# A change to a kernel

A Trainium2 kernel in raw Bass. Each change is traced through the code before it is run; then its result is given, and at the end why.

## The inputs

From the reference program:

~~~python
D_MODEL = 1024
BATCH = 1
SEQ = 128
DEPTH = 2
DEC_BATCH = 1
DEC_SEQ = 512
PAST_LEN = 128
GRID_W = 64
N_HEADS = 16
N_KV_HEADS = 4
HEAD_DIM = D_MODEL // N_HEADS
AXIS_DIM = HEAD_DIM // 2
ROPE_THETA = 10000.0
Q_BLOCK = 128
N_ATTN_LAYERS = (DEPTH + 1) // 2
N_CONV_LAYERS = DEPTH // 2
CONV_W = 3
PEER_HEADS = 8
N_KEYS = 128
N_EXPERTS = N_KEYS * N_KEYS
D_KEY = 256
D_KEY_HALF = D_KEY // 2
PEER_TOPK = 16
TOK_BLOCK = 128
N_MOD = 6
EPS = 1e-6
kernel_name = "hybrid_dit_gqa_shortconv_peer_step"
_drawn_inputs = setup_inputs
def setup_inputs(seed: int = 0) -> dict:
    key = jax.random.key(seed)
    ks = jax.random.split(key, 24)
    f32 = jnp.float32
    D = D_MODEL
    nrm = lambda k, shape, s: jax.random.normal(k, shape, f32) * s
    qkv_cols = (N_HEADS + 2 * N_KV_HEADS) * HEAD_DIM
    return {
        "x_prompt": nrm(ks[0], (BATCH, SEQ, D), 1.0),
        "x_sample": nrm(ks[1], (DEC_BATCH, DEC_SEQ, D), 1.0),
        "cache_k": nrm(ks[2], (DEC_BATCH, N_ATTN_LAYERS, PAST_LEN, N_KV_HEADS, HEAD_DIM), 1.0),
        "cache_v": nrm(ks[3], (DEC_BATCH, N_ATTN_LAYERS, PAST_LEN, N_KV_HEADS, HEAD_DIM), 1.0),
        "c": nrm(ks[4], (DEC_BATCH, D), 1.0),
        "c_ctx": nrm(ks[5], (D,), 1.0),
        "w_ada": nrm(ks[6], (DEPTH, D, N_MOD * D), 0.5 * D ** -0.5),
        "b_ada": nrm(ks[7], (DEPTH, N_MOD * D), 0.02),
        "norm_mix": 1.0 + nrm(ks[8], (DEPTH, D), 0.02),
        "norm_ffn": 1.0 + nrm(ks[9], (DEPTH, D), 0.02),
        "norm_final": 1.0 + nrm(ks[10], (D,), 0.02),
        "w_qkv": nrm(ks[11], (N_ATTN_LAYERS, D, qkv_cols), D ** -0.5),
        "q_gain": 1.0 + nrm(ks[12], (N_ATTN_LAYERS, HEAD_DIM), 0.02),
        "k_gain": 1.0 + nrm(ks[13], (N_ATTN_LAYERS, HEAD_DIM), 0.02),
        "w_o": nrm(ks[14], (N_ATTN_LAYERS, N_HEADS * HEAD_DIM, D), (N_HEADS * HEAD_DIM) ** -0.5),
        "w_bcx": nrm(ks[15], (N_CONV_LAYERS, D, 3 * D), D ** -0.5),
        "conv_w": nrm(ks[16], (N_CONV_LAYERS, CONV_W, D), CONV_W ** -0.5),
        "conv_b": nrm(ks[17], (N_CONV_LAYERS, D), 0.02),
        "w_conv_out": nrm(ks[18], (N_CONV_LAYERS, D, D), D ** -0.5),
        "w_pq": nrm(ks[19], (DEPTH, D, PEER_HEADS * D_KEY), D ** -0.5),
        "sub_keys": nrm(ks[20], (DEPTH, PEER_HEADS, 2, N_KEYS, D_KEY_HALF), D_KEY_HALF ** -0.5),
        "u_exp": nrm(ks[21], (DEPTH, N_EXPERTS, D), D ** -0.5),
        "v_exp": nrm(ks[22], (DEPTH, N_EXPERTS, D), PEER_HEADS ** -0.5),
    }
def setup_inputs(seed=0):
    import zlib
    import numpy as np
    out = dict(_drawn_inputs(seed))
    spreads = {}
    factors = {'cache_k': 5.233,
     'cache_v': 4.45,
     'norm_mix': 2.99,
     'norm_ffn': 4.348,
     'norm_final': 8.329,
     'q_gain': 8.0,
     'k_gain': 2.833,
     'conv_b': 27.588}
    for name, (base, spread) in spreads.items():
        noise = np.random.default_rng([zlib.crc32(name.encode()), seed]).standard_normal(out[name].shape)
        drawn = base * np.exp(spread * noise) if base else spread * noise
        out[name] = __import__('jax').numpy.asarray(drawn.astype(out[name].dtype))
    for name, factor in factors.items():
        out[name] = (out[name] * factor).astype(out[name].dtype)
    return out
~~~

## The kernel

This version passes the check below. Parts that the changes do not touch are left out, as marked.

~~~python
import math
import numpy as np
import concourse.bass as bass
from concourse import mybir
P = 128
ALU = mybir.AluOpType
ACT = mybir.ActivationFunctionType
F32 = mybir.dt.float32
F32R = mybir.dt.float32r
U32 = mybir.dt.uint32
AX_X = mybir.AxisListType.X
D = 1024
DJ = D // P
NS = 512
NP = 128
NT = NS + NP
TT = NT // P
DEPTH = 2
HEADS, KVH, HD = 16, 4, 64
GRID_W = 64
PH, NKEY, TOPK = 8, 128, 16
HC = PH * 2
PICKS = PH * TOPK
EPS = 1e-6
LOWEST = -3.0e38
RAW = 4
NB_E = NKEY
TG = 64
N_ADA, N_QKV, N_WO, N_PQ, N_BCX, N_CO = 48, 12, 8, 16, 24, 8
STREAM = [("ada", N_ADA), ("qkv", N_QKV), ("wo", N_WO), ("pq", N_PQ), ("ada1", N_ADA), ("dense0", 2 * NB_E),
          ("bcx", N_BCX), ("co", N_CO), ("pq1", N_PQ), ("dense1", 2 * NB_E)]
RAW_AT, SPLIT_AT, PROJ_AT = {}, {}, {}
_raw = _split = _proj = 0
for _name, _n in STREAM:
    RAW_AT[_name], SPLIT_AT[_name], PROJ_AT[_name] = _raw, _split, _proj
# ... lines 36 to 38 left out
RING = 4
C_MEAN, C_HEAD, C_SWAP, C_ID, C_IOTA, C_COS, C_SIN = 0, 128, 256, 384, 512, 640, 1152
C_ALL = 1664
def hybrid_step(nc, xT, cond, consts, wstream, bada, gains, hgain, convp, kcache, vcache, subk,
                u_exp, v_exp, u_blocks, v_blocks, g_dram, yT, k_new, v_new):
    off = [16512]
    def sb(name, shape, dt, at=None):
        size = int(np.prod(shape[1:])) * 4
        if at is None:
            at = off[0]
            off[0] += size
        return nc.alloc_sbuf_tensor_at(name, shape, dt, offset=at), at
    X, _ = sb("X", [P, DJ, NT], F32)
    H, at_H = sb("H", [P, DJ, NT], F32)
    HH, at_HH = sb("HH", [P, DJ, NT], F32R)
    HL, _ = sb("HL", [P, DJ, NT], F32R)
    BIG, at_BIG = sb("BIG", [P, HC, NT], F32)
    RW, at_RW = sb("RW", [P, RAW, DJ, P], F32)
    SH, _ = sb("SH", [P, 2, DJ, P], F32R)
    SL, _ = sb("SL", [P, 2, DJ, P], F32R)
    SK, _ = sb("SK", [P, HC, NKEY], F32)
    CO, _ = sb("CO", [P, C_ALL], F32)
    CAND, at_CAND = sb("CAND", [P, PH, TOPK, TOPK], F32)
    WK, at_WK = sb("WK", [P, HC, NKEY], F32)
    HTOK, _ = sb("HTOK", [P, D], F32)
    ACC, _ = sb("ACC", [P, D], F32)
    small, _ = sb("small", [P, 768], F32)
    at_small = [off[0] - 3072]
    def tiny(name, n, dt=F32, shape=None):
        t, _ = sb(name, shape or [P, n], dt, at=at_small[0])
        at_small[0] += 32 * -(-n // 8)
        return t
    CS = tiny("CS", 16, shape=[P, DJ, 2])
    M = tiny("M", 192, shape=[P, DEPTH, N_ADA, 2])
    GS = tiny("GS", 64, shape=[P, DEPTH, 2, DJ, 2])
    BA = tiny("BA", 96, shape=[P, DEPTH, N_ADA])
    GN = tiny("GN", 40, shape=[P, 5, DJ])
    HG = tiny("HG", 10)
    CV = tiny("CV", 32, shape=[P, DJ, 4])
    EP = tiny("EP", 1)
    MX = tiny("MX", 2)
    NB = tiny("NB", 2)
    RS = tiny("RS", 2)
    RI = tiny("RI", 2)
    A16 = tiny("A16", 16)
    Z = tiny("Z", 8)
    assert at_small[0] <= off[0]
    V16, _ = sb("V16", [P, HC, TOPK], F32)
    I16, _ = sb("I16", [P, HC, TOPK], U32)
    IF, _ = sb("IF", [P, HC, TOPK], F32)
    TS, _ = sb("TS", [P, PH, TOPK], F32)
    PO, _ = sb("PO", [P, PH, TOPK], U32)
    AB, _ = sb("AB", [P, 2, PICKS], U32)
    ABF, _ = sb("ABF", [P, 2, PICKS], F32)
    I12, _ = sb("I12", [P, 2, PICKS], F32)
    EI, _ = sb("EI", [P, PICKS], U32)
    EIS, _ = sb("EIS", [P, 2, 4], U32)
    G, _ = sb("G", [P, PH, TOPK], F32)
    AA, _ = sb("AA", [P, PICKS], F32)
    WW, _ = sb("WW", [P, PICKS], F32)
    ROWS, _ = sb("ROWS", [P, RING, D], F32, at=at_BIG)
    WH, _ = sb("WH", [P, 4, NS], F32R, at=at_BIG + 16384)
    WL, _ = sb("WL", [P, 4, NS], F32R, at=at_BIG + 24576)
    GB, _ = sb("GB", [P, 4, NS], F32, at=at_BIG + 32768)
    VH, _ = sb("VH", [P, 4, DJ, P], F32R, at=at_H)
    GE, _ = sb("GE", [P, 2, NS], F32, at=at_H + 16384)
    VL, _ = sb("VL", [P, 4, DJ, P], F32R, at=at_CAND)
    PK, _ = sb("PK", [P, 4, 3, P], F32, at=at_H)
    OH, _ = sb("OH", [P, 2, 4, 2, P], F32, at=at_H + 4 * 3 * P * 4)
    GT, _ = sb("GT", [P, NKEY, TG], F32, at=at_RW)
    EQ, _ = sb("EQ", [P, PICKS, TOPK], F32, at=at_WK)
    SQ, _ = sb("SQ", [P, 2, NT], F32, at=at_H)
    RN, _ = sb("RN", [P, 2, NT], F32, at=at_H + 2 * NT * 4)
    TR, _ = sb("TR", [P, 2, NS], F32, at=at_H + 4 * NT * 4)
    QS, _ = sb("QS", [P, NT], F32, at=at_H)
    PR, _ = sb("PR", [P, 2, NT], F32, at=at_H + NT * 4)
    PT, _ = sb("PT", [P, 2, NT], F32, at=at_H + 3 * NT * 4)
    KC, _ = sb("KC", [P, 2, P], F32, at=at_CAND)
    VC, _ = sb("VC", [P, 2 * P], F32, at=at_CAND + 1024)
    GC, _ = sb("GC", [P, NT], F32, at=at_WK)
    UU, _ = sb("UU", [P, NT], F32, at=at_WK + 2560)
    CC, _ = sb("CC", [P, NT], F32, at=at_CAND)
    RR, _ = sb("RR", [P, NT], F32, at=at_CAND + 2560)
    PS = nc.alloc_psum_tensor("PS", [P, 8, 512], F32)
    PSf = PS[:].rearrange("p b n -> p (b n)")
    def ps_pair(par):
        return PSf[:, par * 1024:par * 1024 + NT]
    MEAN, HEADM, SWAP, ID = (CO[:, c:c + P] for c in (C_MEAN, C_HEAD, C_SWAP, C_ID))
    IOTA = CO[:, C_IOTA:C_IOTA + NKEY]
    J16 = IOTA[:, 0:TOPK]
    COS, SIN = CO[:, C_COS:C_COS + NS], CO[:, C_SIN:C_SIN + NS]
    sem = nc.alloc_semaphore
    x_in, small_in, const_in, cache_in = sem("x_in"), sem("small_in"), sem("const_in"), sem("cache_in")
    sk_in = sem("sk_in")
    raw_in = [sem(f"raw_in{k}") for k in range(RAW)]
    raw_used = sem("raw_used")
    hi_done = sem("hi_done")
    proj_done = sem("proj_done")
    evac_done = sem("evac_done")
    eps_done, cs_done, mod_done = sem("eps_done"), sem("cs_done"), sem("mod_done")
    sq_done, var_done, rt_done, xn_done = sem("sq_done"), sem("var_done"), sem("rt_done"), sem("xn_done")
    h_done, hl_done = sem("h_done"), sem("hl_done")
    hsq_done, hvar_done, hrt_done, hq_done, hrot_done, hrope_done = (
        sem(n) for n in ("hsq_done", "hvar_done", "hrt_done", "hq_done", "hrot_done", "hrope_done"))
    q_staged, score_done, nb_done, exp_done, p_done, pt_done, ptc_done, pv_done, o_done = (
        sem(n) for n in ("q_staged", "score_done", "nb_done", "exp_done", "p_done", "pt_done",
                         "ptc_done", "pv_done", "o_done"))
    oh_done = sem("oh_done")
    act_hi, act_lo = sem("act_hi"), sem("act_lo")
    route_ps, route_read = sem("route_ps"), sem("route_read")
    ht_ps, ht_done = sem("ht_ps"), sem("ht_done")
    sm_in, sm_out = sem("sm_in"), sem("sm_out")
    ei_done, stage_done = sem("ei_done"), sem("stage_done")
# ... lines 152 to 155 left out
        sem(n) for n in ("a_done", "g_done", "acc_done", "yt_done", "peer_done"))
# ... lines 157 to 170 left out
    NORMS = [("mod", 0), ("peer", 0), ("mod", 1), ("peer", 1), ("final", 0)]
    def wait_x(eng, n):
        if n == 0:
            eng.wait_ge(x_in, 16)
        elif n in (1, 3):
            last = PROJ_AT["pq"] if n == 1 else PROJ_AT["pq1"]
            eng.wait_ge(evac_done, 2 + last)
        else:
            eng.wait_ge(peer_done, n // 2)
            eng.wait_ge(v_acc, 4 + (n // 2) * (NB_E // 2) * DJ)
# ... lines 181 to 183 left out
    def _(sp):
        sp.dma_start(CO[:], consts).then_inc(const_in, 16)
        sp.dma_start(CS[:], cond).then_inc(small_in, 16)
        sp.dma_start(BA[:], bada).then_inc(small_in, 16)
        sp.dma_start(GN[:], gains).then_inc(small_in, 16)
# ... lines 189 to 191 left out
        def chunk(c, k):
            sp.dma_start(RW[:, k], wstream[bass.ds(c, 1)].rearrange("o p j n -> (o p) j n")).then_inc(raw_in[k], 16)
        for k in range(RAW):
            chunk(k, k)
        def stream(first, last, skip):
            with sp.Fori(first // RAW, last // RAW) as g:
                for k in range(RAW):
                    sp.wait_ge(raw_used, g * RAW + (k + 1 - RAW))
                    chunk(g * RAW + (k - skip), k)
        def experts(l):
# ... lines 202 to 207 left out
            def expert_chunk(src, b, i, r):
                sp.wait_ge(raw_used, i * 8 + (r0 + r + 1 - RAW))
                sp.dma_start(RW[:, r % RAW], src[bass.ds(b, 1)].rearrange("o p j n -> (o p) j n")
                             ).then_inc(raw_in[r % RAW], 16)
            def blocks(i, last=False):
                for k in range(4):
                    if not (last and k == 3):
                        expert_chunk(u_blocks[l], i * 4 + (k + 1), i, 2 * k + 1)
                    expert_chunk(v_blocks[l], i * 4 + k, i, 2 * k + (1 if last and k == 3 else 2))
                    sp.wait_ge(w_done, i * 4 + (l * NB_E + k + 1))
                    sp.dma_start(GB[:, k], g_dram[bass.ds(i * 4 + k, 1)].rearrange("o p t -> (o p) t")
                                 ).then_inc(gb_in[k], 16)
# ... lines 220 to 228 left out
    def _(pool):
        def split_low(name, n):
            s0 = SPLIT_AT[name]
            with pool.Fori(0, n // RAW) as i:
                for k in range(RAW):
                    pool.wait_ge(hi_done, i * RAW + (s0 + k + 1))
                    nc.gpsimd.tensor_tensor(SL[:, k % 2], RW[:, k], SH[:, k % 2].bitcast(F32),
                                            ALU.subtract).then_inc(raw_used, 1)
        def low(dst, r, upper, hi):
            pool.wait_ge(hi_done, hi)
            nc.gpsimd.tensor_tensor(dst, RW[:, r % RAW], upper.bitcast(F32), ALU.subtract).then_inc(raw_used, 1)
        def blocks(l, i, call, last=False):
            s0 = SPLIT_AT[f"dense{l}"]
            for k in range(4):
# ... lines 243 to 248 left out
                for q in (2 * k, 2 * k + 1):
                    pool.wait_ge(row_used, (i - 16 * (call % 2)) * 8 + (n0 + q + 1))
                    pool.sem_inc(rows_asked)
                    nc.gpsimd.indirect_dma_start(
                        ROWS[:, q % RING], None, table,
                        bass.IndirectOffsetOnAxis(ap=EIS[:, k // 2, q % 4:q % 4 + 1], axis=0)).then_inc(row_in[q % RING], 16)
                end = last and k == 3
                if not end:
                    low(SL[:, (k + 1) % 2], 2 * k + 1, SH[:, (k + 1) % 2], i * 8 + (s0 + 2 * k + 2))
                low(VL[:, k], 2 * k + (1 if end else 2), VH[:, k], i * 8 + (s0 + 2 * k + (2 if end else 3)))
        def experts(l):
            pool.wait_ge(ei_done, l + 1)
            pool.wait_ge(pick_done, 4 * (l + 1))
            low(SL[:, 0], 0, SH[:, 0], SPLIT_AT[f"dense{l}"] + 1)
            with pool.Fori(0, 16) as i:
                blocks(l, i, 2 * l)
            with pool.Fori(16, 31) as i:
                blocks(l, i, 2 * l + 1)
            blocks(l, 31, 2 * l + 1, last=True)
        for name, n in (("qkv", N_QKV), ("wo", N_WO), ("pq", N_PQ)):
            split_low(name, n)
        experts(0)
        for name, n in (("bcx", N_BCX), ("co", N_CO), ("pq1", N_PQ)):
            split_low(name, n)
        experts(1)
    @block.tensor
    def _(pe):
        mm = nc.tensor.matmul
        def modulation(name, first=0, end=N_ADA):
            g0 = RAW_AT[name] // RAW
            with pe.Fori(first // RAW, end // RAW) as i:
                for k in range(RAW):
                    pe.wait_ge(raw_in[k], i * 16 + 16 * (g0 + 1))
                    for j in range(DJ):
                        last = mm(PSf[:, bass.ds(i * (2 * RAW) + (6 * 512 + 2 * k), 2)], RW[:, k, j], CS[:, j],
                                  start=(j == 0), stop=(j == DJ - 1))
                    last.then_inc(raw_used, 1)
        def variance(n):
            for j in range(DJ):
                pe.wait_ge(sq_done, n * DJ + j + 1)
                mm(PSf[:, 2048:2048 + NS], MEAN, H[:, j, 0:NS], start=(j == 0), stop=(j == DJ - 1))
                last = mm(PSf[:, 2560:2560 + NP], MEAN, H[:, j, NS:NT], start=(j == 0), stop=(j == DJ - 1))
            last.then_inc(var_done, 1)
        def chunk_product(k):
            for j in range(DJ):
                for n, (w, a) in enumerate(((SH, HH), (SH, HL), (SL, HH))):
                    st, sp_ = (j == 0 and n == 0), (j == DJ - 1 and n == 2)
                    mm(PSf[:, (k % 2) * 1024:(k % 2) * 1024 + NS], w[:, k % 2, j], a[:, j, 0:NS], start=st, stop=sp_)
                    last = mm(PSf[:, (k % 2) * 1024 + NS:(k % 2) * 1024 + NT], w[:, k % 2, j], a[:, j, NS:NT],
                              start=st, stop=sp_)
            return last
        def chunk_product_tokens(k):
            for t in range(TT):
                for j in range(DJ):
                    for n, (w, a) in enumerate(((SH, HH), (SH, HL), (SL, HH))):
                        last = mm(PSf[:, (k % 2) * 1024 + t * P:(k % 2) * 1024 + (t + 1) * P],
                                  a[:, j, t * P:(t + 1) * P], w[:, k % 2, j],
                                  start=(j == 0 and n == 0), stop=(j == DJ - 1 and n == 2))
            return last
        def wait_chunk(s, raw, k):
            pe.wait_ge(raw_used, raw + k + 1)
            pe.wait_ge(evac_done, s + k + 1)
        def project(name, n):
            with pe.Fori(0, n // RAW) as i:
                for k in range(RAW):
                    wait_chunk(i * RAW + PROJ_AT[name], i * RAW + RAW_AT[name], k)
                    chunk_product(k).then_inc(proj_done, 1)
        pe.sem_inc(proj_done, 2)
        pe.sem_inc(gq_done, 2)
        pe.sem_inc(a_prod, 2)
        pe.sem_inc(v_prod, 16)
        pe.wait_ge(const_in, 16)
        pe.wait_ge(cs_done, 1)
        modulation("ada")
        variance(0)
        pe.wait_ge(hl_done, DJ)
        project("qkv", 8)
        for k in range(RAW):
            wait_chunk(PROJ_AT["qkv"] + 8, RAW_AT["qkv"] + 8, k)
            (chunk_product if k < 2 else chunk_product_tokens)(k).then_inc(proj_done, 1)
        for c in range(11):
            if c < 10:
                pe.wait_ge(hsq_done, c + 1)
                mm(PSf[:, (c % 2) * 1024:(c % 2) * 1024 + NS], HEADM, SQ[:, c % 2, 0:NS], start=True, stop=True)
                mm(PSf[:, (c % 2) * 1024 + NS:(c % 2) * 1024 + NT], HEADM, SQ[:, c % 2, NS:NT],
                   start=True, stop=True).then_inc(hvar_done, 1)
            if c > 0:
                pe.wait_ge(hq_done, c)
                if c > 2:
                    pe.wait_ge(hrope_done, c - 2)
                mm(PSf[:, 2048 + ((c - 1) % 2) * 512:2560 + ((c - 1) % 2) * 512], SWAP, BIG[:, c - 1, 0:NS],
                   start=True, stop=True).then_inc(hrot_done, 1)
        pe.wait_ge(hrope_done, 10)
        pe.wait_ge(cache_in, 32)
        for m in range(2):
            with pe.Fori(0, 4) as jj:
                j10 = jj * 10 + 40 * m
                pe.wait_ge(q_staged, jj + (4 * m + 1))
                def scores(u):
# ... lines 348 to 358 left out
                    last.then_inc(score_done, 1)
                def turn(u):
                    pe.wait_ge(p_done, j10 + (u + 1))
                    if u >= 1:
                        pe.wait_ge(ptc_done, j10 + u)
                    for kt in range(5 if u % 5 < 4 else 1):
                        last = nc.tensor.transpose(PSf[:, 2048 + kt * P:2048 + (kt + 1) * P],
                                                   PR[:, u % 2, kt * P:(kt + 1) * P], ID)
                    last.then_inc(pt_done, 1)
# ... lines 368 to 394 left out
        def route_and_gather(l, name):
            variance(2 * l + 1)
            pe.wait_ge(hl_done, DJ * (2 * l + 2))
            project(name, N_PQ)
            pe.wait_ge(sk_in, 16 * (l + 1))
            pe.wait_ge(evac_done, 2 + PROJ_AT[name] + N_PQ)
            tiles = (TT - 1,) + tuple(range(TT - 1))
            def route_scores(r):
                t, n = tiles[r], l * TT + r
                if n > 0:
                    pe.wait_ge(route_read, n)
                for hc in range(HC):
                    last = mm(PSf[:, hc * P:(hc + 1) * P], BIG[:, hc, t * P:(t + 1) * P], SK[:, hc],
                              start=True, stop=True)
                last.then_inc(route_ps, 1)
            def picks(r):
                pe.wait_ge(pick_ready, l * 4 + r)
                pe.wait_ge(ht_done, l + 1)
                if r > 1:
                    pe.wait_ge(pick_done, l * 4 + r - 1)
                for q, src in enumerate((I12[:, 0], I12[:, 1], G[:].rearrange("p h k -> p (h k)"))):
                    last = nc.tensor.transpose(PSf[:, 2048 + q * P:2048 + (q + 1) * P], src, ID)
                last.then_inc(pick_ps, 1)
            def quads(tg):
                q0 = l * (NS // 4) + tg * (TG // 4)
                with pe.Fori(0, TG // 8) as i:
                    for par in range(2):
                        pe.wait_ge(oh_ready, i * 2 + (q0 + par + 1))
                        pe.wait_ge(gt_done, i * 2 + (q0 + par + 1))
                        for q in range(4):
                            last = mm(PSf[:, 3072 + par * 512 + q * P:3072 + par * 512 + (q + 1) * P],
                                      OH[:, par, q, 0], OH[:, par, q, 1], start=True, stop=True)
                        last.then_inc(gq_done, 1)
            route_scores(0)
            for j in range(DJ):
                last = nc.tensor.transpose(PSf[:, 2048 + j * P:2048 + (j + 1) * P], H[:, j, NS:NT], ID)
            last.then_inc(ht_ps, 1)
            if l == 0:
                modulation("ada1", 0, N_ADA // 2)
            route_scores(1)
            if l == 0:
                modulation("ada1", N_ADA // 2, N_ADA)
            route_scores(2)
            picks(1)
            for r in range(2, TT):
                quads(2 * (r - 2))
                if r + 1 < TT:
                    route_scores(r + 1)
                picks(r)
                quads(2 * (r - 2) + 1)
            quads(6)
            quads(7)
            pe.wait_ge(gt_done, 2 + (l + 1) * 128)
            r0 = RAW_AT[f"dense{l}"]
            def u_product(i, k, n):
                if isinstance(i, int) and i == 0 and k == 0:
                    pe.wait_ge(raw_used, r0 + 1)
                else:
                    pe.wait_ge(raw_used, i * 8 + (r0 + 2 * k))
                pe.wait_ge(gelu_done, n + 1)
                for j in range(DJ):
                    for q, (w, a) in enumerate(((SH, HH), (SH, HL), (SL, HH))):
                        last = mm(PSf[:, (k % 2) * 512:(k % 2) * 512 + NS], w[:, k % 2, j], a[:, j, 0:NS],
                                  start=(j == 0 and q == 0), stop=(j == DJ - 1 and q == 2))
                last.then_inc(a_prod, 1)
            def v_product(i, k, n):
                b0 = (k - 2 - k % 2) % 4
                if k % 2 == 0:
                    pe.wait_ge(wl_done, n + 2)
                    end = isinstance(i, int) and i == NB_E // 4
                    pe.wait_ge(raw_used, i * 8 + (r0 + 2 * k + (0 if end else 1)))
                for q in range(4):
                    dj = 4 * (k % 2) + q
# ... lines 468 to 472 left out
                    last.then_inc(v_prod, 1)
            def blocks(i, first=False):
                for k in range(4):
                    n = i * 4 + (l * NB_E + k)
                    u_product(i, k, n)
                    if not (first and k < 2):
                        v_product(i, k, n)
# ... lines 480 to 485 left out
            for j in range(DJ):
                last = nc.tensor.transpose(PSf[:, 3072 + j * P:3072 + (j + 1) * P], ACC[:, j * P:(j + 1) * P], ID)
            last.then_inc(yt_done, 1)
        route_and_gather(0, "pq")
        variance(2)
        pe.wait_ge(hl_done, 3 * DJ)
        project("bcx", N_BCX)
        pe.wait_ge(act_lo, 2)
        project("co", N_CO)
        route_and_gather(1, "pq1")
        variance(4)
    @block.scalar
    def _(act):
        def split_high(name, g, k, s):
            act.wait_ge(raw_in[k], g * 16 + 16)
            act.wait_ge(proj_done, s + 1)
            nc.scalar.copy(SH[:, k % 2], RW[:, k]).then_inc(hi_done, 1)
        def split_all(name, n):
            with act.Fori(0, n // RAW) as i:
                for k in range(RAW):
                    split_high(name, i + RAW_AT[name] // RAW, k, i * RAW + (PROJ_AT[name] + k))
        def norm(n):
            wait_x(act, n)
            for j in range(DJ):
                nc.scalar.square(H[:, j], X[:, j]).then_inc(sq_done, 1)
            act.wait_ge(var_done, n + 1)
            nc.scalar.activation(RR[:], PSf[:, 2048:2048 + NT], ACT.Sqrt, bias=EP[:]).then_inc(rt_done, 1)
            if n == 0:
                act.wait_ge(mod_done, 1)
            if n == 2:
                act.wait_ge(mod_done, 2)
            for j in range(DJ):
                act.wait_ge(xn_done, n * DJ + j + 1)
                if n == 4:
                    nc.scalar.activation(H[:, j], H[:, j], ACT.Copy, scale=GN[:, 4, j:j + 1]).then_inc(y_done, 1)
                    continue
                f = n % 2
                for s, (a, b) in enumerate(((NS, NT), (0, NS))):
                    nc.scalar.activation(H[:, j, a:b], H[:, j, a:b], ACT.Identity,
                                         scale=GS[:, n // 2, f, j, s:s + 1],
                                         bias=M[:, n // 2, 3 * f * DJ + j, s:s + 1])
                act.drain()
                nc.scalar.copy(HH[:, j], H[:, j]).then_inc(h_done, 1)
        act.wait_ge(eps_done, 1)
        act.wait_ge(small_in, 16 * 5)
        nc.scalar.activation(CS[:], CS[:], ACT.Silu).then_inc(cs_done, 1)
        act.dma_start(SK[:], subk[0]).then_inc(sk_in, 16)
        norm(0)
        act.wait_ge(hl_done, DJ)
        act.dma_start(KC[:], kcache).then_inc(cache_in, 16)
        act.dma_start(VC[:], vcache).then_inc(cache_in, 16)
        split_all("qkv", N_QKV)
        act.wait_ge(evac_done, 2 + N_QKV)
        act.dma_start(v_new, BIG[:, 10:12, NS:NT]).then_inc(out_done, 16)
        for c in range(11):
            if c < 10:
                if c >= 2:
                    act.wait_ge(hvar_done, c - 1)
                nc.scalar.square(SQ[:, c % 2], BIG[:, c]).then_inc(hsq_done, 1)
            if c >= 1:
                act.wait_ge(hvar_done, c)
                if c > 2:
                    act.wait_ge(hq_done, c - 2)
                nc.scalar.activation(RN[:, (c - 1) % 2], ps_pair((c - 1) % 2), ACT.Sqrt, bias=EP[:]).then_inc(hrt_done, 1)
        act.wait_ge(hrope_done, 10)
        act.dma_start(k_new, BIG[:, 8:10, NS:NT]).then_inc(out_done, 16)
        for m in range(2):
            with act.Fori(0, 4) as jj:
                j10 = jj * 10 + 40 * m
                nc.scalar.mul(QS[:], BIG[:, bass.ds(jj + 4 * m, 1)].rearrange("p o n -> p (o n)"), HD ** -0.5).then_inc(q_staged, 1)
                for u in range(11):
                    if u < 10:
# ... lines 558 to 562 left out
                    if u >= 1:
# ... lines 564 to 566 left out
                        if v >= 2:
                            act.wait_ge(pv_done, j10 + (v - 1))
                        nc.scalar.copy(PT[:, v % 2, 0:w], PSf[:, 2048:2048 + w]).then_inc(ptc_done, 1)
                act.wait_ge(pv_done, j10 + 10)
                nc.scalar.copy(HH[:, bass.ds(jj + 4 * m, 1)].rearrange("p o n -> p (o n)"),
                               PSf[:, 3072:3072 + NT]).then_inc(o_done, 1)
        split_all("wo", N_WO)
        def gathers(l, name):
            norm(2 * l + 1)
            split_all(name, N_PQ)
            def layout(tg):
                if tg > 0 or l > 0:
                    act.wait_ge(gw_done, 16 * (l * (NS // TG) + tg))
                with act.Fori(0, TG // 8) as i:
                    for par in range(2):
                        act.wait_ge(gq_done, i * 2 + ((l * 8 + tg) * (TG // 4) + par + 3))
                        out = GT[:, :, bass.ds(i * 8 + par * 4, 4)].rearrange("p i t -> p t i")
                        nc.scalar.copy(out, PSf[:, 3072 + par * 512:3072 + (par + 1) * 512].rearrange(
                            "p (t i) -> p t i", t=4)).then_inc(gt_done, 1)
            act.wait_ge(ht_ps, l + 1)
            nc.scalar.copy(HTOK[:], PSf[:, 2048:3072]).then_inc(ht_done, 1)
            for r in range(TT):
                if r > 1:
                    layout(2 * (r - 2))
                act.wait_ge(sm_in, l * TT + r + 1)
                nc.scalar.activation(G[:], G[:], ACT.Exp).then_inc(sm_out, 1)
                if r > 0:
                    act.wait_ge(pick_ps, l * 4 + r)
                    nc.scalar.copy(PK[:, r - 1].rearrange("p q t -> p (q t)"), PSf[:, 2048:2048 + 3 * P]).then_inc(pick_done, 1)
                if r > 1:
                    layout(2 * (r - 2) + 1)
            if l == 0:
                act.dma_start(SK[:], subk[1]).then_inc(sk_in, 16)
            layout(6)
            layout(7)
            g0 = RAW_AT[f"dense{l}"] // RAW
            def high(dst, i, r):
                act.wait_ge(raw_in[r % RAW], (i * 2 + (g0 + r // RAW + 1)) * 16)
                nc.scalar.copy(dst, RW[:, r % RAW]).then_inc(hi_done, 1)
            def blocks(i, last=False):
                for k in range(4):
                    n = i * 4 + (l * NB_E + k)
                    if not (last and k == 3):
                        act.wait_ge(a_prod, n + 2)
                        high(SH[:, (k + 1) % 2], i, 2 * k + 1)
# ... lines 612 to 617 left out
                    act.wait_ge(w_done, n + 5)
                    nc.scalar.copy(WH[:, k], GE[:, k % 2]).then_inc(wh_done, 1)
            act.wait_ge(a_prod, 2 + l * NB_E)
            high(SH[:, 0], 0, 0)
# ... lines 622 to 625 left out
            with act.Fori(16, 31) as i:
                blocks(i)
            blocks(31, last=True)
        gathers(0, "pq")
        norm(2)
        split_all("bcx", N_BCX)
        act.wait_ge(evac_done, 2 + PROJ_AT["co"])
        for j in range(DJ):
            last = nc.scalar.copy(HH[:, j], BIG[:, j])
        last.then_inc(act_hi, 1)
        split_all("co", N_CO)
        gathers(1, "pq1")
        norm(4)
        act.wait_ge(y_done, DJ)
        act.dma_start(yT, H[:]).then_inc(out_done, 16)
        act.wait_ge(out_done, 48)
    @block.vector
    def _(dve):
        v = nc.vector
        def modulation(l):
            name = "ada1" if l else "ada"
            dve.wait_ge(raw_used, RAW_AT[name] + N_ADA)
            v.tensor_tensor(M[:, l], PSf[:, 3072:3072 + 96].rearrange("p (c s) -> p c s", s=2),
                            BA[:, l].unsqueeze(2).to_broadcast([P, N_ADA, 2]), ALU.add)
            dve.drain()
            for f in range(2):
                last = v.scalar_tensor_tensor(GS[:, l, f], M[:, l, (3 * f + 1) * DJ:(3 * f + 2) * DJ], 1.0,
                                              GN[:, 2 * l + f].unsqueeze(2).to_broadcast([P, DJ, 2]), ALU.add, ALU.mult)
            last.then_inc(mod_done, 1)
        def norm(n):
            dve.wait_ge(rt_done, n + 1)
            v.reciprocal(RR[:], RR[:])
            dve.drain()
            for j in range(DJ):
                v.tensor_tensor(H[:, j], X[:, j], RR[:], ALU.mult).then_inc(xn_done, 1)
            if n == 4:
                return
            for j in range(DJ):
                dve.wait_ge(h_done, (n if n < 4 else 0) * DJ + j + 1)
                v.tensor_tensor(HL[:, j], H[:, j], HH[:, j].bitcast(F32), ALU.subtract).then_inc(hl_done, 1)
        def copy_out(name, n):
            with dve.Fori(0, n // RAW) as i:
                for k in range(RAW):
                    dve.wait_ge(proj_done, i * RAW + (PROJ_AT[name] + k + 3))
                    v.tensor_copy(BIG[:, bass.ds(i * RAW + k, 1)].rearrange("p o n -> p (o n)"),
                                  ps_pair(k % 2)).then_inc(evac_done, 1)
        def gate_scalar(i, k, l, s):
            return M[:, l].rearrange("p c s -> p (c s)")[:, bass.ds(i * (2 * RAW) + (2 * 2 * DJ + 2 * k + s), 1)]
        def residual_out(name, n):
            with dve.Fori(0, n // RAW) as i:
                for k in range(RAW):
                    dve.wait_ge(proj_done, i * RAW + (PROJ_AT[name] + k + 3))
                    for s, (a, b) in enumerate(((NS, NT), (0, NS))):
                        x = X[:, bass.ds(i * RAW + k, 1), a:b].rearrange("p o n -> p (o n)")
                        last = v.scalar_tensor_tensor(x, ps_pair(k % 2)[:, a:b], gate_scalar(i, k, int(name == "co"), s), x,
                                                      ALU.mult, ALU.add)
                    last.then_inc(evac_done, 1)
        def top16(vals, idx, src, wk, n, after_read=None):
# ... lines 684 to 698 left out
        def route_halves(n):
            dve.wait_ge(route_ps, n + 1)
            top16(V16, I16, lambda i: PSf[:, i * P:(i + 1) * P], lambda i: WK[:, i], HC, route_read)
            v.tensor_copy(IF[:], I16[:])
            vv = V16[:].rearrange("p (h c) k -> p h c k", c=2)
            v.tensor_tensor(CAND[:], vv[:, :, 0].unsqueeze(3).to_broadcast([P, PH, TOPK, TOPK]),
                            vv[:, :, 1].unsqueeze(2).to_broadcast([P, PH, TOPK, TOPK]), ALU.add)
            dve.drain()
        def route(n, picks_before):
# ... lines 708 to 714 left out
            v.tensor_scalar(AB[:, 1], po, 15, None, ALU.bitwise_and)
            v.tensor_tensor(G[:], TS[:], TS[:, :, 0:1].to_broadcast([P, PH, TOPK]), ALU.subtract).then_inc(sm_in, 1)
            dve.drain()
            v.tensor_copy(ABF[:], AB[:])
# ... lines 719 to 729 left out
            if n % TT == 0:
                v.scalar_tensor_tensor(EI[:], I12[:, 0], float(NKEY), I12[:, 1], ALU.mult, ALU.add).then_inc(ei_done, 1)
            dve.wait_ge(sm_out, n + 1)
            v.tensor_reduce(Z[:], G[:], AX_X, ALU.add)
# ... lines 734 to 737 left out
        def experts(l):
# ... lines 739 to 768 left out
            def wait_row(i, q):
                dve.wait_ge(row_in[q % RING], i * 32 + 16 * (l * 64 + q // RING + 1))
            def u_pick(i, q):
                wait_row(i, q)
                v.tensor_tensor_reduce(ROWS[:, q % RING], ROWS[:, q % RING], HTOK[:], 1.0, 0.0, ALU.mult, ALU.add,
                                       A16[:, q:q + 1]).then_inc(row_used, 1)
            def v_pick(i, q):
                wait_row(i, q)
                v.scalar_tensor_tensor(ACC[:], ROWS[:, q % RING], AA[:, bass.ds(i * 8 + (q - 128), 1)], ACC[:],
                                       ALU.mult, ALU.add).then_inc(row_used, 1)
                dve.drain()
            def add_chunk(n, k, q):
                dj = 4 * (k % 2) + q
                dve.wait_ge(v_prod, (n - k % 2) * 4 + (dj - 8 + 17))
                x = X[:, dj, 0:NS]
                v.scalar_tensor_tensor(x, PSf[:, 1024 + q * 512:1536 + q * 512], M[:, l, 5 * DJ + dj, 1:2], x,
                                       ALU.mult, ALU.add).then_inc(v_acc, 1)
            def blocks(i, pick, first=False):
                for k in range(4):
                    n = i * 4 + (l * NB_E + k)
                    dve.wait_ge(gelu_done, n + 3)
                    dve.wait_ge(gb_in[k], i * 16 + 16 * (l * 32 + 1))
                    v.tensor_tensor(GE[:, k % 2], GE[:, k % 2], GB[:, k], ALU.mult).then_inc(w_done, 1)
                    if not (first and k < 2):
                        add_chunk(n, k, 0)
                    dve.wait_ge(wh_done, n + 1)
                    v.tensor_tensor(WL[:, k], GE[:, k % 2], WH[:, k].bitcast(F32), ALU.subtract).then_inc(wl_done, 1)
                    for q in (2 * k, 2 * k + 1):
                        pick(i, q)
                    if not (first and k < 2):
                        for q in range(1, 4):
                            add_chunk(n, k, q)
            def u_blocks_(i, first=False):
                blocks(i, u_pick, first)
                dve.drain()
                v.tensor_copy(AA[:, bass.ds(i * 8, 8)], A16[:, 0:8])
                dve.drain()
            dve.wait_ge(ht_done, l + 1)
            blocks(0, u_pick, first=True)
            dve.drain()
# ... lines 809 to 824 left out
            for j in range(DJ):
                x = X[:, j, NS:NT]
                last = v.scalar_tensor_tensor(x, PSf[:, 3072 + j * P:3072 + (j + 1) * P],
                                              M[:, l, 5 * DJ + j, 0:1], x, ALU.mult, ALU.add)
            last.then_inc(peer_done, 1)
        dve.sem_inc(evac_done, 2)
        dve.sem_inc(row_used, RING)
        dve.sem_inc(gt_done, 2)
        dve.sem_inc(gelu_done, 2)
        dve.sem_inc(v_acc, 4)
        dve.sem_inc(wl_done, 2)
        dve.sem_inc(w_done, 4)
        dve.sem_inc(oh_done, 1)
        v.memset(EP[:], EPS).then_inc(eps_done, 1)
        dve.wait_ge(small_in, 16 * 5)
        modulation(0)
        norm(0)
        copy_out("qkv", N_QKV)
        for c in range(11):
            if c < 10:
                dve.wait_ge(hrt_done, c + 1)
                v.reciprocal(RN[:, c % 2], RN[:, c % 2])
                dve.drain()
                v.scalar_tensor_tensor(BIG[:, c], BIG[:, c], HG[:, c:c + 1], RN[:, c % 2],
                                       ALU.mult, ALU.mult).then_inc(hq_done, 1)
            if c >= 1:
                b = c - 1
                dve.wait_ge(hrot_done, c)
                v.tensor_tensor(TR[:, b % 2], PSf[:, 2048 + (b % 2) * 512:2560 + (b % 2) * 512], SIN, ALU.mult)
                v.tensor_tensor(BIG[:, b, 0:NS], BIG[:, b, 0:NS], COS, ALU.mult)
                dve.drain()
                v.tensor_tensor(BIG[:, b, 0:NS], BIG[:, b, 0:NS], TR[:, b % 2], ALU.add).then_inc(hrope_done, 1)
        for m in range(2):
            with dve.Fori(0, 4) as jj:
                j10 = jj * 10 + 40 * m
                for u in range(11):
                    if u < 10:
# ... lines 862 to 865 left out
                        v.tensor_scalar(NB[:, u % 2:u % 2 + 1], MX[:, u % 2:u % 2 + 1], -1.0, None,
                                        ALU.mult).then_inc(nb_done, 1)
                    if u >= 1:
                        b = u - 1
# ... lines 870 to 873 left out
                        v.tensor_scalar(PR[:, b % 2, 0:w], PR[:, b % 2, 0:w], RI[:, b % 2:b % 2 + 1], None,
                                        ALU.mult).then_inc(p_done, 1)
                dve.wait_ge(o_done, jj + (4 * m + 1))
                v.tensor_tensor(HL[:, bass.ds(jj + 4 * m, 1)].rearrange("p o n -> p (o n)"), PSf[:, 3072:3072 + NT],
                                HH[:, bass.ds(jj + 4 * m, 1)].rearrange("p o n -> p (o n)").bitcast(F32),
                                ALU.subtract).then_inc(oh_done, 1)
        dve.drain().then_inc(act_lo, 1)
        residual_out("wo", N_WO)
# ... lines 882 to 886 left out
        with dve.Fori(0, 2) as i:
            for q in range(12):
# ... lines 889 to 892 left out
                def tap(n):
                    return cv[:, bass.ds(i * 16 + (jl * 4 + n), 1)]
# ... lines 895 to 897 left out
                elif part == 1:
                    v.tensor_tensor(UU[:], GC[:], ps, ALU.mult).then_inc(evac_done, 1)
                    dve.drain()
                    v.tensor_scalar(CC[:], UU[:], tap(1), tap(3), ALU.mult, ALU.add)
# ... lines 902 to 908 left out
                else:
                    v.tensor_tensor(BIG[:, bass.ds(i * 4 + jl, 1)].rearrange("p o n -> p (o n)"), CC[:], ps,
                                    ALU.mult).then_inc(evac_done, 1)
                    dve.drain()
        dve.wait_ge(act_hi, 1)
# ... lines 914 to 938 left out
def kernel(x_prompt, x_sample, cache_k, cache_v, c, c_ctx, w_ada, b_ada, norm_mix, norm_ffn, norm_final,
# ... lines 940 to 942 left out
    def cols(w):
        return np.ascontiguousarray(w.reshape(DJ, P, -1, P).transpose(2, 1, 0, 3))
# ... lines 945 to 976 left out
    ap = {n: nc.dram_tensor(n, v.shape, F32, kind="ExternalInput").ap() for n, v in ins.items()}
    op = {n: nc.dram_tensor(n, s, F32, kind="ExternalOutput").ap() for n, s in outs.items()}
    hybrid_step(nc, ap["xT"], ap["cond"], ap["consts"], ap["wstream"], ap["bada"], ap["gains"], ap["hgain"],
                ap["convp"], ap["kcache"], ap["vcache"], ap["subk"], [ap["u_exp0"], ap["u_exp1"]],
                [ap["v_exp0"], ap["v_exp1"]], ap["u_blk"], ap["v_blk"],
                nc.dram_tensor("router_weights", (NB_E, P, NS), F32, kind="Internal").ap(), op["yT"], op["k_new"], op["v_new"])
# ... lines 983 to 989 left out
~~~

## The check

Each version is built for the chip and then run in the instruction-level simulator with its race detector on. The run must end, and the outputs must be finite and agree with the reference within bounds. A version can fail by a data race, a semaphore race, a deadlock, NaN or inf, wrong values, a read of memory that it has not written, or a refusal by the build. The simulator fills memory that was never written with NaN and refuses most reads of bytes that still belong to an earlier tile. The race detector takes semaphore waits and drains, with what follows from them, as order. Queue order serves between TensorE's matmuls and transposes, except in the row-tile case below; on another engine it does not order a compute instruction's write after an earlier compute instruction's read, whatever the distance. It also counts as data races, when nothing orders them, two engines on one PSUM bank and 32-partition quadrant, reads included; two matmuls from different row tiles of one tiling mode into one bank and quadrant; and two Pool instructions in which different Q7 cores both read or both write the same 16 partitions, the cores being counted from each operand's start partition. A wait on an engine's compute instruction covers its earlier compute instructions. Most reads of SBUF or PSUM bytes last written under another tensor's name are refused, padding included.

## Change 1, to the kernel above

~~~diff
--- before.py
+++ after.py
@@ -96,6 +96,7 @@
     G, _ = sb("G", [P, PH, TOPK], F32)
     AA, _ = sb("AA", [P, PICKS], F32)
     WW, _ = sb("WW", [P, PICKS], F32)
+    MR, _ = sb("MR", [P, 2, 2 * P], F32)
     ROWS, _ = sb("ROWS", [P, RING, D], F32, at=at_BIG)
     WH, _ = sb("WH", [P, 4, NS], F32R, at=at_BIG + 16384)
     WL, _ = sb("WL", [P, 4, NS], F32R, at=at_BIG + 24576)
@@ -123,6 +124,8 @@
     PSf = PS[:].rearrange("p b n -> p (b n)")
     def ps_pair(par):
         return PSf[:, par * 1024:par * 1024 + NT]
+    def at_var(n):
+        return 2048 if n else 0
     MEAN, HEADM, SWAP, ID = (CO[:, c:c + P] for c in (C_MEAN, C_HEAD, C_SWAP, C_ID))
     IOTA = CO[:, C_IOTA:C_IOTA + NKEY]
     J16 = IOTA[:, 0:TOPK]
@@ -136,6 +139,7 @@
     proj_done = sem("proj_done")
     evac_done = sem("evac_done")
     eps_done, cs_done, mod_done = sem("eps_done"), sem("cs_done"), sem("mod_done")
+    row_copied, row_turned = sem("row_copied"), sem("row_turned")
     sq_done, var_done, rt_done, xn_done = sem("sq_done"), sem("var_done"), sem("rt_done"), sem("xn_done")
     h_done, hl_done = sem("h_done"), sem("hl_done")
     hsq_done, hvar_done, hrt_done, hq_done, hrot_done, hrope_done = (
@@ -276,18 +280,36 @@
         mm = nc.tensor.matmul
         def modulation(name, first=0, end=N_ADA):
             g0 = RAW_AT[name] // RAW
-            with pe.Fori(first // RAW, end // RAW) as i:
-                for k in range(RAW):
+            n0 = N_ADA // 2 * int(name == "ada1")
+            def rows(i, h):
+                for k in (2 * h, 2 * h + 1):
                     pe.wait_ge(raw_in[k], i * 16 + 16 * (g0 + 1))
-                    for j in range(DJ):
-                        last = mm(PSf[:, bass.ds(i * (2 * RAW) + (6 * 512 + 2 * k), 2)], RW[:, k, j], CS[:, j],
-                                  start=(j == 0), stop=(j == DJ - 1))
-                    last.then_inc(raw_used, 1)
+                pe.wait_ge(row_copied, i * 2 + (n0 + h + 1))
+                for j in range(DJ):
+                    last = mm(PSf[0:2, 2560 + h * 1024:2816 + h * 1024].rearrange("p (k n) -> p k n", k=2),
+                              CS[:, j], RW[:, 2 * h:2 * h + 2, j], start=(j == 0), stop=(j == DJ - 1))
+                last.then_inc(raw_used, 2)
+            def turn(i, h):
+                pe.wait_ge(row_copied, i * 2 + (n0 + h + 3))
+                for k in range(2):
+                    last = mm(PSf[:, bass.ds(i * (2 * RAW) + (6 * 512 + 4 * h + 2 * k), 2)],
+                              MR[0:2, h, k * P:(k + 1) * P], ID[0:2, 0:2], start=True, stop=True)
+                last.then_inc(row_turned, 1)
+            i0, i1 = first // RAW, end // RAW
+            rows(i0, 0)
+            rows(i0, 1)
+            turn(i0, 0)
+            with pe.Fori(i0 + 1, i1) as i:
+                rows(i, 0)
+                turn(i - 1, 1)
+                rows(i, 1)
+                turn(i, 0)
+            turn(i1 - 1, 1)
         def variance(n):
             for j in range(DJ):
                 pe.wait_ge(sq_done, n * DJ + j + 1)
-                mm(PSf[:, 2048:2048 + NS], MEAN, H[:, j, 0:NS], start=(j == 0), stop=(j == DJ - 1))
-                last = mm(PSf[:, 2560:2560 + NP], MEAN, H[:, j, NS:NT], start=(j == 0), stop=(j == DJ - 1))
+                mm(PSf[:, at_var(n):at_var(n) + NS], MEAN, H[:, j, 0:NS], start=(j == 0), stop=(j == DJ - 1))
+                last = mm(PSf[:, at_var(n) + NS:at_var(n) + NT], MEAN, H[:, j, NS:NT], start=(j == 0), stop=(j == DJ - 1))
             last.then_inc(var_done, 1)
         def chunk_product(k):
             for j in range(DJ):
@@ -317,10 +339,12 @@
         pe.sem_inc(gq_done, 2)
         pe.sem_inc(a_prod, 2)
         pe.sem_inc(v_prod, 16)
+        pe.sem_inc(row_turned, 2)
         pe.wait_ge(const_in, 16)
         pe.wait_ge(cs_done, 1)
-        modulation("ada")
+        modulation("ada", 0, 8)
         variance(0)
+        modulation("ada", 8, N_ADA)
         pe.wait_ge(hl_done, DJ)
         project("qkv", 8)
         for k in range(RAW):
@@ -430,6 +454,7 @@
                 last = nc.tensor.transpose(PSf[:, 2048 + j * P:2048 + (j + 1) * P], H[:, j, NS:NT], ID)
             last.then_inc(ht_ps, 1)
             if l == 0:
+                pe.wait_ge(ht_done, 1)
                 modulation("ada1", 0, N_ADA // 2)
             route_scores(1)
             if l == 0:
@@ -504,12 +529,17 @@
             with act.Fori(0, n // RAW) as i:
                 for k in range(RAW):
                     split_high(name, i + RAW_AT[name] // RAW, k, i * RAW + (PROJ_AT[name] + k))
-        def norm(n):
+        def squares(n):
             wait_x(act, n)
             for j in range(DJ):
                 nc.scalar.square(H[:, j], X[:, j]).then_inc(sq_done, 1)
+        def root(n):
             act.wait_ge(var_done, n + 1)
-            nc.scalar.activation(RR[:], PSf[:, 2048:2048 + NT], ACT.Sqrt, bias=EP[:]).then_inc(rt_done, 1)
+            nc.scalar.activation(RR[:], PSf[:, at_var(n):at_var(n) + NT], ACT.Sqrt, bias=EP[:]).then_inc(rt_done, 1)
+        def norm(n):
+            if n > 0:
+                squares(n)
+                root(n)
             if n == 0:
                 act.wait_ge(mod_done, 1)
             if n == 2:
@@ -526,10 +556,22 @@
                                          bias=M[:, n // 2, 3 * f * DJ + j, s:s + 1])
                 act.drain()
                 nc.scalar.copy(HH[:, j], H[:, j]).then_inc(h_done, 1)
+        def copy_rows(name, first=0, end=N_ADA):
+            n0 = N_ADA // 2 * int(name == "ada1")
+            with act.Fori(first // RAW, end // RAW) as i:
+                for h in range(2):
+                    act.wait_ge(raw_used, i * RAW + (RAW_AT[name] + 2 * h + 2))
+                    act.wait_ge(row_turned, i * 2 + (n0 + h + 1))
+                    nc.scalar.copy(MR[0:2, h], PSf[0:2, 2560 + h * 1024:2816 + h * 1024]).then_inc(row_copied, 1)
+        act.sem_inc(row_copied, 2)
         act.wait_ge(eps_done, 1)
         act.wait_ge(small_in, 16 * 5)
         nc.scalar.activation(CS[:], CS[:], ACT.Silu).then_inc(cs_done, 1)
         act.dma_start(SK[:], subk[0]).then_inc(sk_in, 16)
+        squares(0)
+        copy_rows("ada", 0, 8)
+        root(0)
+        copy_rows("ada", 8, N_ADA)
         norm(0)
         act.wait_ge(hl_done, DJ)
         act.dma_start(KC[:], kcache).then_inc(cache_in, 16)
@@ -588,6 +630,8 @@
             for r in range(TT):
                 if r > 1:
                     layout(2 * (r - 2))
+                if l == 0 and r < 2:
+                    copy_rows("ada1", r * N_ADA // 2, (r + 1) * N_ADA // 2)
                 act.wait_ge(sm_in, l * TT + r + 1)
                 nc.scalar.activation(G[:], G[:], ACT.Exp).then_inc(sm_out, 1)
                 if r > 0:
@@ -644,7 +688,7 @@
         v = nc.vector
         def modulation(l):
             name = "ada1" if l else "ada"
-            dve.wait_ge(raw_used, RAW_AT[name] + N_ADA)
+            dve.wait_ge(row_turned, 2 + N_ADA // 2 * (l + 1))
             v.tensor_tensor(M[:, l], PSf[:, 3072:3072 + 96].rearrange("p (c s) -> p c s", s=2),
                             BA[:, l].unsqueeze(2).to_broadcast([P, N_ADA, 2]), ALU.add)
             dve.drain()
@@ -662,6 +706,16 @@
                 return
             for j in range(DJ):
                 dve.wait_ge(h_done, (n if n < 4 else 0) * DJ + j + 1)
+                v.tensor_tensor(HL[:, j], H[:, j], HH[:, j].bitcast(F32), ALU.subtract).then_inc(hl_done, 1)
+        def norm_first():
+            dve.wait_ge(rt_done, 1)
+            v.reciprocal(RR[:], RR[:])
+            dve.drain()
+            for j in range(DJ):
+                v.tensor_tensor(H[:, j], X[:, j], RR[:], ALU.mult).then_inc(xn_done, 1)
+            modulation(0)
+            for j in range(DJ):
+                dve.wait_ge(h_done, j + 1)
                 v.tensor_tensor(HL[:, j], H[:, j], HH[:, j].bitcast(F32), ALU.subtract).then_inc(hl_done, 1)
         def copy_out(name, n):
             with dve.Fori(0, n // RAW) as i:
@@ -837,8 +891,7 @@
         dve.sem_inc(oh_done, 1)
         v.memset(EP[:], EPS).then_inc(eps_done, 1)
         dve.wait_ge(small_in, 16 * 5)
-        modulation(0)
-        norm(0)
+        norm_first()
         copy_out("qkv", N_QKV)
         for c in range(11):
             if c < 10:
~~~

### Trace

1. The hunks, in order:
   - `MR` is added, [P, 2, 256] F32, 2048 bytes per partition.
   - `at_var(n)` puts the norm-0 variance at PSUM column 0 instead of 2048.
   - Semaphores `row_copied` and `row_turned` are added.
   - PE `modulation` becomes `rows` (banks 5 and 7) plus `turn` (bank 6); `variance` uses `at_var`.
   - PE presets `row_turned` to 2 and splits "ada" at chunk 8 around `variance(0)`.
   - PE waits `ht_done` 1 before "ada1".
   - ACT `norm` splits into `squares`, `root` and the rest; `copy_rows` is added for "ada" and in the `gathers` loop for "ada1"; `row_copied` is preset to 2.
   - DVE `modulation` waits `row_turned`; `norm_first` puts `modulation(0)` after the xn products.

2. Space. From 16512: X, H, HH, HL 81920; BIG 40960; RW 16384; SH and SL 16384; SK 8192; CO 6656; CAND and WK 16384; HTOK and ACC 8192; small 3072. These sum to 198144. V16, I16, IF add 3072; TS and PO 1024; AB, ABF, I12 3072; EI 512; EIS 32; G, AA, WW 1536. Total 207392, so `MR` starts at 223904 and ends at 225952. The Trainium skill's SBUF page gives 224 KiB (229376) active per partition, with 16 KiB of descriptor scratch; the base 16512 already skips that much. 3424 bytes remain.

3. Operands of `rows`. `CS[:, j]` is [128, 2] stationary and `RW[:, 2h:2h+2, j]` is [128, 2, 128] moving, so the output is [2, 256], viewed as [2, 2, 128]. Columns 2560 to 2815 lie in bank 5 and 3584 to 3839 in bank 7, one bank each. The eight j share one group, started at j=0. Nothing else accumulates in those banks meanwhile.

4. Operands of `turn`. Stationary `MR[0:2, h, kP:(k+1)P]` is K=2, M=128; moving `ID[0:2, 0:2]` gives out[m, n] = MR[n, m]. The column is 3072 + 8i + 4h + 2k, and chunk c = 4i + 2h + k gives 3072 + 2c, which matches the DVE view `(c s)`. Each `start=True` clears bits of bank 6 but not data, as the PSUM page of the Trainium skill states, so earlier columns survive. All turns use the same row tile and none accumulates.

5. Does the handshake count right? `row_copied` starts at 2, and copy (i, h) raises it to 2i + h + 3 in "ada".
   - rows(0,0) and rows(0,1) need 1 and 2, which the preset meets.
   - turn(0,0) needs 3, which is copy (0,0).
   - rows(1,0) also needs 3, so bank 5 has been read before it is overwritten. rows(1,1) needs 4, copy (0,1).
   - copy (0,0) needs `row_turned` 1; copy (1,0) needs 3, which is turn(0,0), so `MR[:, 0]` is free.
   - Last trip, i=11: copy (11,1) reaches 26, and turn(11,1) needs 22+1+3 = 26. Its increment takes `row_turned` to 26, which is what DVE's `2 + 24` wants.
   - "ada1" has n0 = 24, so rows(0,0) needs 25, and the final `row_turned` is 50 = 2 + 48.

6. Can the order cycle? PE goes rows(0,0), rows(0,1), turn(0,0), rows(1,0), turn(0,1), rows(1,1), turn(1,0), turn(1,1). ACT copies (0,0), (0,1), (1,0), (1,1). Each PE wait names a copy whose rows were issued earlier, and each copy wait names an earlier turn. At the split, turn(1,1) follows copy (1,1), then comes `variance(0)`, while ACT goes from `copy_rows("ada", 0, 8)` to `root(0)`. The squares were issued before the copies. Copy (2,0) needs `row_turned` 5, already given by turn(1,0). The order is consistent.

7. `raw_used` now rises by 2. Copy (i, h) waits for 4i + 2h + 2 above the base, exactly the rows increment. SP's odd thresholds are met by the increment that covers both chunks, and PE has waited both `raw_in`. During "ada" Pool has no `hi_done` to act on. Before "ada1", `project` waited for all of pq's `raw_used`, and Pool's experts wait for `ei_done` and `pick_done`. Thus only PE increments it in these spans.

8. Norm 0. The variance writes columns 0 to 639, banks 0 and 1, while ACT may read banks 5 or 7. `root(0)` reads banks 0 and 1 while PE goes on into banks 5 and 7. The first qkv product into banks 0 and 1 waits `hl_done` 8, which follows `rt_done`. `squares(0)` waits `x_in` itself. DVE overwrites H after `rt_done`, hence after PE's variance reads and ACT's squares.

9. `norm_first` and ACT. `modulation(0)` waits 26 turns, which need ACT's second `copy_rows`; ACT runs that before its `mod_done` wait. DVE's xn products do not wait on ACT beyond `rt_done`. BA and GN are covered by `small_in`. DVE reads bank 6 only after the last turn, and PE's next bank-6 write comes in attention, far behind `hl_done`. No loop closes here.

10. "ada1" and the banks. The HTOK transposes fill banks 4 and 5, which ACT reads. rows h=0 would hit bank 5 during that read, but `pe.wait_ge(ht_done, 1)` orders it. `picks` writes columns 2048 to 2431, bank 4 only. `route_scores` stays in banks 0 to 3. `quads` uses banks 6 and 7, and bank 7's last reader, copy (11,1), was awaited by turn(11,1).

11. "ada1" and progress. ACT at r=0 copies trips 0 to 5 before `sm_in` 1; PE's first half is entered behind `ht_done`, already given. At r=1 the second half follows `route_scores(1)`, which needs `route_read` 1 from `route_halves(0)`. DVE's route 1 waits `sm_out` 2, after those copies. The DVE call of `modulation(1)` is in left-out lines: placed before route 0 raises `sm_in`, it would now block, since ACT's second half sits behind `sm_in` 1. A call at or after the second routing tile is safe. That position is not visible.

12. First reads. `MR[0:2, h]` is written in full (256 columns) under its own name before each turn, and `ID` arrives under `const_in`, awaited by PE. RR is written by `root(0)` under its own name before the reciprocal. Norms 1 to 4 still call `squares` and `root` at column 2048, unchanged.

13. Weighing. Nothing printed fails. The riskiest new access is the bank-5 write of "ada1" against ACT's HTOK read, closed by `pe.wait_ge(ht_done, 1)`. The residual risk is the hidden position of `modulation(1)`, which would show as a deadlock. The forecast is a pass.

Verdict before the run: it passes the check (chance of passing: 86 in 100).

### Result

The version passed the check. It also gave the right result on a Trainium2 chip.

## Why change 1 passed

A near version failed with a data race:

~~~text
PsumBankConflict: PSUM bank conflict (core 0): Activation READ(PS) and the earlier PE WRITE(PS) both use PSUM bank 5, partitions 0-31, and nothing orders them: the earlier instruction is PE instruction #16 and engine Activation is only synchronized with PE instructions through #8.
Prior Instruction I-1291 :  PE Matmult out=[dt.float32@PS_set+2816:[[4096, 2], [1, 256]]] in=[dt.float32@RW_54_set+2944:[[4096, 128], [1024, 2], [1, 128]], dt.float32@CS_64_set+14:[[16, 128], [1, 2]]] start_tensor_calc=False stop_tensor_calc=True tile_size=(128, 32) tile_position=(0, 0)  update:S[raw_used]+=2
[cut]
~~~

From that version to this one (the hunks that bear on the fault; 8 others are left out):

~~~diff
--- before.py
+++ after.py
@@ -285,5 +287,5 @@
                 pe.wait_ge(row_copied, i * 2 + (n0 + h + 1))
                 for j in range(DJ):
-                    last = mm(PSf[0:2, 2560 + h * 256:2816 + h * 256].rearrange("p (k n) -> p k n", k=2),
+                    last = mm(PSf[0:2, 2560 + h * 1024:2816 + h * 1024].rearrange("p (k n) -> p k n", k=2),
                               CS[:, j], RW[:, 2 * h:2 * h + 2, j], start=(j == 0), stop=(j == DJ - 1))
                 last.then_inc(raw_used, 2)
@@ -554,5 +563,5 @@
                     act.wait_ge(raw_used, i * RAW + (RAW_AT[name] + 2 * h + 2))
                     act.wait_ge(row_turned, i * 2 + (n0 + h + 1))
-                    nc.scalar.copy(MR[0:2, h], PSf[0:2, 2560 + h * 256:2816 + h * 256]).then_inc(row_copied, 1)
+                    nc.scalar.copy(MR[0:2, h], PSf[0:2, 2560 + h * 1024:2816 + h * 1024]).then_inc(row_copied, 1)
         act.sem_inc(row_copied, 2)
         act.wait_ge(eps_done, 1)
~~~

The easiest place to break was the overlap in `rows` and `copy_rows`: ACT copies half 0 while PE writes half 1. `copy_rows` waits only for its own half's `raw_used` increment and for a turn issued before it, and `pe.wait_ge(row_copied, i * 2 + (n0 + h + 1))` for h=1 does not wait for the current copy of half 0 (rows(0,1) needs 2, the preset). The two halves therefore run side by side and must lie in different banks.

The passing lines use `2560 + h * 1024`: columns 2560 and 3584, banks 5 and 7. The near version used `2560 + h * 256`: columns 2560 and 2816, both in bank 5. Its message names the PE write at `PS_set+2816` (operand `RW_54_set+2944`, which is h=1, j=7), an ACT read of bank 5, and Activation synchronized only through PE #8 against #16. Eight matmuls are rows(0,0); the next eight are rows(0,1). The read is likely copy (0,0).

The rule, two engines on one bank and quadrant at once even at disjoint columns, stands in the Trainium skill's PSUM page and in the check.

The split "ada" call, `at_var` and `pe.wait_ge(ht_done, 1)` are not what this message is about.

The trace in hindsight. The forecast was right. Steps 3 and 5 decided it: banks 5 and 7 each hold one half, `row_copied` 3 and 4 free each bank for its next rows, and `row_turned` 3 frees `MR[:, 0]`. Neither step says that ACT's copy of one half overlaps PE's write of the other; the bank split is needed for that.

Step 8 is false where it says "ACT may read banks 5 or 7" during `variance(0)`: turn(1,1) waits `row_copied` 2+1+3 = 6, copy (1,1), the last copy before `root(0)`, so no copy runs then.

Step 11 left the `modulation(1)` call open, in left-out lines; the pass settles that it does not block. Step 11 is too broad where it calls any call "at or after the second routing tile" safe: `quads` writes bank 6 from column 3072, so `modulation(1)` must also read that bank before the first `quads` runs. Step 9's next bank-6 write, in attention, also rested on left-out lines. Its "26 turns" is false: `row_turned` 26 is the preset of 2 and 24 turns.

To carry over. When a change double-buffers a small PSUM result between TensorE and ScalarE, check that the two halves lie in different 2 KiB banks (or at least in different 32-partition quadrants), not merely at different columns, wherever one half is read while the other is written.
